# A change to a kernel

A Trainium2 kernel in raw Bass. Each change is traced through the code before it is run; then its result is given, and at the end why.

## The inputs

From the reference program:

~~~python
D_MODEL = 1024
BATCH = 1
SEQ = 1024
DEPTH = 1
DEC_BATCH = 8
DEC_SEQ = 4
PAST_LEN = 256
PAGE_SIZE = 128
HEAD_DIM = 64
W_FOX = D_MODEL // 4
W_NSA = D_MODEL // 4
W_HG = D_MODEL // 2
H_FOX = W_FOX // HEAD_DIM
H_NSA = W_NSA // HEAD_DIM
DK_HG = 128
DV_HG = 128
H_HG = W_HG // DV_HG
N_NSA_BRANCH_KV = 6
P_IN = 3 * W_FOX + H_FOX + W_NSA + N_NSA_BRANCH_KV * HEAD_DIM + 3 * H_NSA + 2 * H_HG * DK_HG + 2 * W_HG
Q_BLOCK = 128
FOX_FGATE_BIAS = 4.0
CMP_LEN = 32
CMP_STRIDE = 16
CMP_HIDDEN = 128
SLC_LEN = 64
SLC_TOPN = 16
N_LOCAL_FORCED = 2
WINDOW = 512
N_BUCKETS = 32
MAX_DIST = 128
HG_CHUNK = 64
N_EXPERTS = 16
N_GROUPS = 4
E_PER_GROUP = N_EXPERTS // N_GROUPS
TOPK = 2
D_EXPERT = 256
ALPHA = (2 * DEPTH) ** 0.25
BETA = (8 * DEPTH) ** -0.25
EPS = 1e-5
NEG = -1e30
BIG = 1e30
TINY = 1e-30
F32 = jnp.float32
kernel_name = 'hybrid_fox_nsa_hgrn2_grouped_moe_step'
~~~

The reference program's inputs, by name, type and shape:

~~~text
x_prompt: float32 [1, 1024, 1024]
x_sample: float32 [8, 4, 1024]
cache_fox_kv: float32 [1, 20, 128, 2, 4, 64]
cache_fox_logf: float32 [1, 20, 128, 4]
cache_nsa_kv: float32 [1, 20, 128, 4, 64]
state_nsa_win: float32 [1, 8, 256, 2, 64]
state_hgrn: float32 [1, 8, 4, 128, 128]
page_table: int32 [8, 2]
ln_in_g: float32 [1024]
ln_in_b: float32 [1024]
w_in: float32 [1, 1024, 3472]
b_in: float32 [1, 3472]
hg_lb_logits: float32 [1, 512]
hg_norm_g: float32 [1, 128]
nsa_cmp_w1: float32 [1, 2, 32, 64, 128]
nsa_cmp_w2: float32 [1, 2, 128, 64]
nsa_cmp_pe: float32 [1, 2, 32, 64]
rel_bias_table: float32 [32, 4]
w_out: float32 [1, 1024, 1024]
ln1_g: float32 [1, 1024]
ln1_b: float32 [1, 1024]
router_w: float32 [1024, 16]
router_bias: float32 [16]
exp_w1: float32 [1, 16, 1024, 256]
exp_w3: float32 [1, 16, 1024, 256]
exp_w2: float32 [1, 16, 256, 1024]
ln2_g: float32 [1, 1024]
ln2_b: float32 [1, 1024]
~~~

## The kernel

This version passes the check below. Parts that the changes do not touch are left out, as marked.

~~~python
import math
from contextlib import ExitStack
import numpy as np
import concourse.bass as bass
from concourse import mybir
F32 = mybir.dt.float32
I32 = mybir.dt.int32
ALU = mybir.AluOpType
ACT = mybir.ActivationFunctionType
AXX = mybir.AxisListType.X
P = 128
D = 1024
NC = D // P
# ... lines 14 to 16 left out
NTOK = SEQ + NS
NT = 9
# ... lines 19 to 22 left out
NE, FE = 16, 256
HR = 64
HALVES = NE + (2 * NTOK - NE) // HR
SEG = HALVES // 4
TILES = HALVES // 2
SLOTS = HALVES * HR
NLIM = -(-NTOK // HR)
assert HALVES == 4 * SEG
ALPHA = 2 ** 0.25
# ... lines 32 to 34 left out
TINY = 1e-30
# ... lines 36 to 55 left out
CONST = {}
def shape_constants():
# ... lines 58 to 73 left out
    q_of, bk = i // 32, i % 32
# ... lines 75 to 95 left out
    put("limits", np.tile(np.where(np.arange(NLIM) > 0, np.arange(NLIM) * float(HR), -1.0), (P, 1)))
    put("iota", np.tile(np.arange(P) * 1.0, (P, 1)))
    tokens = np.arange(NT)[None, :] * P + i[:, None]
    put("token_id", np.tile(np.where(tokens < NTOK, tokens, 0), (1, 2)))
    put("token", (np.arange(NT)[None, :] * P + i[:, None] < NTOK))
    put("logit_sum", (i[:, None] % 32 == np.arange(NE)[None, :]))
# ... lines 102 to 104 left out
    for n, m_ in enumerate(LEVELS):
# ... lines 106 to 118 left out
class Events:
    def __init__(self, nc, ctx, known):
        self.nc, self.ctx, self.known = nc, ctx, known
# ... lines 122 to 133 left out
class Engine:
# ... lines 135 to 138 left out
    def at(self, event):
        key, n = self.ev.known[event] if self.ev.known else ("counting", 1)
        return self.ev.sem(key), n
    def own(self):
        return self.ev.sem(self.last), self.ev.count[self.last]
    def done(self, *events):
        self.last = self.key
        return self.ev.add(self.key, 1, events)
# ... lines 147 to 162 left out
    def drained(self, ring, *events):
        return self.done(("drained", ring, self.jobs[ring]), *events)
def build(nc, t_in, t_out, known):
    ctx = ExitStack()
    with ctx:
        return program(nc, ctx, t_in, t_out, known)
def program(nc, ctx, I, O_, known):
    ev = Events(nc, ctx, known)
    arena = ctx.enter_context(nc.sbuf_tensor("arena", [P, 53200], F32))
    banks = {r: [ctx.enter_context(nc.psum_tensor(f"{r}{n}", [P, 512], F32))[:, :] for n in range(4)] for r in ("vec", "act")}
# ... lines 173 to 179 left out
        def take(self, n, *shape, dt=F32):
            a = arena[:, self.at:self.at + n]
            self.at += n
            assert self.at <= 53200, self.at
            if dt is not F32:
                a = a.bitcast(dt)
            if len(shape) == 1:
                a = a.rearrange("p (a b) -> p a b", a=shape[0])
            if len(shape) == 2:
                a = a.rearrange("p (a b c) -> p a b c", a=shape[0], b=shape[1])
            return a
# ... lines 191 to 194 left out
    C = {n: consts[:, a:a + w] for n, (a, w) in CONST.items()}
    ident, ones = C["ident"], C["ones"]
# ... lines 197 to 203 left out
    pt_sb, tabX = z.take(16, dt=I32), z.take(H)
# ... lines 205 to 223 left out
    b_v, lvmask, reset, bcol, ebl = z.take(512), z.take(1024, 8, dt=I32), z.take(NTOK), z.take(20), z.take(16)
# ... lines 225 to 247 left out
    S = [[z.take(1024) for _ in range(2)] for _ in range(2)]
# ... lines 249 to 259 left out
    zr = Zone(attention_end + NC * D)
    KC, VC, KCs, VCs, LFc = zr.take(64), zr.take(64), zr.take(120), zr.take(DB * 64, DB), zr.take(DB * NP * H, DB, NP)
    z = Zone(body + 4 * NTOK)
    X = z.take(NT * D, NT)
# ... lines 264 to 276 left out
    z.take(3 * NC * 512)
    Wd = Zone(body - 4 * NTOK).take(4 * 2 * D, 4, 2)
    rbias, rw = zr.take(NE), zr.take(NC * 32, NC)
    zk = Zone(53200 - DB * PAST)
    assert zr.at <= zk.at
    rs, csum = zr.take(NT * NE, NT), zr.take(10 * NE, 10)
    KK = zk.take(DB * PAST, DB, NP)
    rb, rm, r1, r2, slot = (zr.take(NT * NE, NT) for _ in range(5))
# ... lines 285 to 290 stand in the diff
    row_of, tile_of, row_token = zr.take(2 * NT), zr.take(2 * NT), zr.take(TILES, dt=I32)
    row_int, tile_int = zr.take(2 * NT, dt=I32), zr.take(2 * NT, dt=I32)
    zi, zx = Zone(z.at), Zone(z.at)
    in_row, in_tile = zi.take(2 * NT * HR, 2 * NT), zi.take(2 * NT * HALVES, 2 * NT)
    rcmp = zi.take(HALVES * NE, HALVES)
    hid, hT = [zx.take(FE) for _ in range(2)], [zx.take(2 * P, 2) for _ in range(2)]
    eb = [zx.take(FE) for _ in range(2)]
    xg = [X[:, n, :].rearrange("p (c n) -> p c n", c=NC) for n in range(4)]
    in_turn, before_it, upto = (zx.take(TILES * 8, TILES) for _ in range(3))
    in_place, ordered = zx.take(8 * P, 8), zx.take(8 * 40, 8, 5)
    marks = ordered.rearrange("p t v n -> p (t v n)")[:, 0:TILES * 8]
    turn_slot = zx.take(2 * NT)
    turn, over_turn, totals, starts = zx.take(2 * NT), zx.take(2 * NT), zx.take(TILES), zx.take(TILES)
    last_turn, place, place_tile, place_row = (zx.take(8) for _ in range(4))
    place_int, tile8_int, row8_int = (zx.take(8, dt=I32) for _ in range(3))
    order_int, order_c = zx.take(24, 3, dt=I32), zx.take(16, 2)
# ... lines 307 to 323 left out
    def unit_keys(kind, i):
        if kind == "cmp":
            return 0, min(8 * i + 7, NCMP), 1
        first = max(0, i - 4) if kind == "win" else 0
        return first * P, (i + 1 - first) * P, i + 1 - first
# ... lines 329 to 331 left out
    def score_chunks(i, kinds):
# ... lines 333 to 335 left out
        return [(j, a, min(512, unit_keys(kind, i)[1] - a)) for a in (0, 512) for j, kind in enumerate(kinds) if a < unit_keys(kind, i)[1]]
    def bias_pieces(h, i, kind, a, n):
        first, L, _ = unit_keys(kind, i)
# ... lines 339 to 367 left out
    def at_position(stream, j):
        return bass.ds(j + stream * SEG, 1)
    def load_gate_up(e, stream, expert, **only):
        slot, one = (stream + 1) % 4, bass.ds(expert, 1)
        for dst, src in ((Wgu[:, slot, :, 0:FE], I["exp_w1"]), (Wgu[:, slot, :, FE:], I["exp_w3"])):
            e.dma_start(dst, src[0, one].rearrange("e (c p) f -> p (e c) f", p=P), **only).then_inc(msem[f"gu{stream}_loaded"], 16)
    def load_down(e, stream, expert, **only):
        slot, one = (stream + 1) % 4, bass.ds(expert, 1)
        e.dma_start(Wd[:, slot], I["exp_w2"][0, one].rearrange("e (c p) f -> p (e c) f", p=P), **only).then_inc(msem[f"d{stream}_loaded"], 16)
    @block.sync
    def _(e):
        E = Engine(ev, e, "sync")
        xp, xs = I["x_prompt"][0], I["x_sample"].rearrange("b t d -> (b t) d")
        e.dma_start(onehot[0:33, :], I["bucket_rows"]).then_inc(*E.moved("bucket_in"))
        for t in range(NT):
            e.dma_start(X1[:rows(t), t, :], xp[t * P:(t + 1) * P] if t < 8 else xs).then_inc(*E.moved(f"x{t}_in"))
            if t == 2:
                e.dma_start(ident, I["consts"][:, 0:P]).then_inc(*E.moved("ident_in"))
                for n, name in enumerate(("ln_in_g", "ln_in_b")):
# ... lines 387 to 391 left out
        def load_w(k):
# ... lines 393 to 395 left out
            for a, c, n in ([w_blocks[0][x] for x in (1, 0, 2, 3)] if k == 0 else w_blocks[k]):
                e.dma_start(dst[:, :, a:a + n], w_view[:, :, c:c + n]).then_inc(*(E.moved(f"w{k % 2}_in", ("w_in", k)) if k else E.moved(f"first{a // P}_in", ("w_in", 0, a // P))))
# ... lines 398 to 441 left out
        def page_of(n):
            return bass.ds(e.value_load(pt_sb[0:1, n:n + 1], min_val=0, max_val=kvp.shape[0] - 1), 1)
# ... lines 444 to 471 left out
        e.dma_start(rw[:, :, 0:NE], I["router_w"].rearrange("(c p) n -> p c n", p=P)).then_inc(*E.moved("router_in"))
        e.dma_start(rbias, bcast(I["router_bias"], NE)).then_inc(*E.moved("router_in"))
# ... lines 474 to 500 left out
        load_gate_up(e, 0, 0)
        load_down(e, 0, 0)
        e.wait_ge(*E.at("x1 normalised"))
        e.dma_start(ln_g, bcast(I["ln2_g"][0], D)).then_inc(*E.moved("ln2_in"))
        e.dma_start(ln_b, bcast(I["ln2_b"][0], D)).then_inc(*E.moved("ln2_in"))
        e.wait_ge(*E.at("experts known"))
        def expert_at(stream, j):
            return e.value_load(ek_int[0:1, at_position(stream, j)], min_val=0, max_val=NE - 1)
# ... lines 509 to 515 stand in the diff
        def next_gate_up(j, p):
            first, second = ((stream, expert_at(stream, j), fresh_at(stream, j)) for stream in (p, 2 + p))
            e.wait_ge(msem["gu_filled"], 2 * j + p - 1)
            for stream, expert, fresh in (first, second):
                load_gate_up(e, stream, expert, cond=fresh)
        def next_down(j, p):
            first, second = ((stream, expert_at(stream, j), fresh_at(stream, j)) for stream in (p, 2 + p))
            e.wait_ge(msem["dn_filled"], 4 * j + 2 * p - 2)
            for stream, expert, fresh in (first, second):
                load_down(e, stream, expert, cond=fresh)
# ... lines 526 to 540 left out
    def _(e):
        E = Engine(ev, e, "tensor")
        E.banks = banks
        mm = e.matmul
# ... lines 545 to 552 left out
        def turn_normal(g):
            for t in GROUPS[g]:
                e.wait_ge(*E.at(("x normal", t)))
            for c in range(NC):
# ... lines 557 to 559 left out
                for n, t in enumerate(GROUPS[g]):
# ... lines 561 to 599 left out
        for n, piece in enumerate(pieces_of(0)):
# ... lines 601 to 689 left out
        def turn_sparse_keys(t):
# ... lines 691 to 693 left out
            for n, a in enumerate((0, 64, 256 if t % 2 else 192)):
# ... lines 695 to 749 left out
        def decay_rows(h):
            for g in range(2):
                e.wait_ge(*E.free("vec"))
                bk = E.bank("vec")
                for c in range(4):
                    lf = LF[:, 4 * g + c, h:h + 1].to_broadcast([P, P])
                    last = mm(bk[:, c * P:(c + 1) * P], lf, C["negtri"], start=True, stop=True)
                last.then_inc(*E.filled("vec"))
        def scores(d):
            h, i, kinds = PAIRS[d]
            for j, a, n in score_chunks(i, kinds):
                kind = kinds[j]
                first, L, nb = unit_keys(kind, i)
# ... lines 763 to 773 left out
        def transposes(d):
            h, i, kinds = PAIRS[d]
            e.wait_ge(*E.at(("probs", d)))
            for j, kind in enumerate(kinds):
# ... lines 778 to 785 left out
        def values(d):
# ... lines 787 to 797 left out
            else:
                bk = E.banks["summed"][0]
                first, L, nb = unit_keys("win", i)
# ... lines 801 to 866 left out
        def turn_sample_keys():
            e.wait_ge(*E.free("vec"))
            bk = E.bank("vec")
            for j, src in enumerate((fkv8[:NS, 0:P], fkv8[:NS, P:2 * P], nkvg8[:NS, 64:192], nkvg8[:NS, 256:384])):
# ... lines 871 to 888 left out
        def sample_biases():
# ... lines 890 to 893 left out
            mm(bk[:, 0:P], LFr[:, 0, :], C["negtri"], start=True, stop=True)
            mm(bk[:, P:2 * P], LFr[:, 0, :], C["negones"], start=True, stop=False)
            mm(bk[:, P:2 * P], LFr[:, 1, :], C["negtri"], start=False, stop=True)
            mm(bk[:, 2 * P:SK], LFr[:, 0, :], C["negones"][:, 0:NS], start=True, stop=False)
            mm(bk[:, 2 * P:SK], LFr[:, 1, :], C["negones"][:, 0:NS], start=False, stop=False)
            mm(bk[:, 2 * P:SK], LFn, C["s_negtri"], start=False, stop=True).then_inc(*E.filled("vec"))
            e.wait_ge(*E.free("vec"))
            bk = E.bank("vec")
            mm(bk[:, 0:SKC], TX, C["s_onehot"], start=True, stop=True).then_inc(*E.filled("vec"))
            e.wait_ge(*E.free("vec"))
            bk = E.bank("vec")
            mm(bk[:, 0:12], C["s_sel"][:NS, :], GT[:NS, 8, :], start=True, stop=True).then_inc(*E.filled("vec"))
# ... lines 906 to 1014 left out
        def sum_logits(g):
# ... lines 1016 to 1018 left out
            for n, t in enumerate(ROUTED[g]):
                last = mm(bk[:rows(t), n * NE:(n + 1) * NE], parts[:, n * P:n * P + rows(t)], C["logit_sum"], start=True, stop=True)
# ... lines 1021 to 1058 left out
        e.wait_ge(*E.at("choices"))
        e.wait_ge(*E.free("vec"))
        bk = E.bank("vec")
        n = NT * NE
        mm(bk[:, 0:n], C["before"], rm.rearrange("p t n -> p (t n)"), start=True, stop=False)
        mm(bk[:, 0:n], ones, csum[:, 0:NT, :].rearrange("p t n -> p (t n)"), start=False, stop=True)
        mm(bk[:, n:n + NE], ones, csum[:, NT, :], start=True, stop=True).then_inc(*E.filled("vec"))
        e.wait_ge(*E.free("vec"))
# ... lines 1067 to 1074 stand in the diff
        n = TILES * 8
        mm(order_bank[:, 0:n], C["before"], in_turn.rearrange("p k t -> p (k t)"), start=True, stop=False)
        mm(order_bank[:, 0:n], ones, before_it.rearrange("p k t -> p (k t)"), start=False, stop=True)
        mm(order_bank[:, n:n + TILES], ones, upto[:, :, 7], start=True, stop=True).then_inc(*E.done("turns summed"))
        def turn_rows(k, b, buffer):
            e.wait_ge(msem[f"x{b}_loaded"], 8 * k - 8 * b + 16)
            if after(k, 1):
                e.wait_ge(msem["xt_by_act"], k)
# ... lines 1083 to 1092 left out
        def gate_up(k, j, p):
# ... lines 1094 to 1099 left out
            for c in range(NC):
                for g in range(2):
                    o, slot = slice(HR * g, HR * g + HR), (2 * g + p + 1) % 4
                    last = mm(gu_bank[p][o], xgT[p][:, c, o], Wgu[:, slot, c, :], start=c == 0, stop=c == NC - 1)
            last.then_inc(msem["gu_filled"], 1)
        def down(k, j, p):
# ... lines 1106 to 1108 left out
            for half, done in enumerate(("y_left", "y_right")):
                e.wait_ge(msem[done], k + 1)
                for f in range(2):
                    for g in range(2):
                        o, slot = slice(HR * g, HR * g + HR), (2 * g + p + 1) % 4
# ... lines 1114 to 1118 left out
        e.wait_ge(*E.at("places known"))
        for t in range(8):
            last = mm(order_bank[:, 256:296], in_place[:, t, :], ordered[:, t].rearrange("p v n -> p (v n)"), start=t == 0, stop=t == 7)
        last.then_inc(*E.done("order known"))
# ... lines 1123 to 1141 left out
    def _(e):
        E = Engine(ev, e, "scalar")
        E.banks = banks
# ... lines 1145 to 1200 left out
        for n, piece in enumerate(pieces_of(0)):
# ... lines 1202 to 1300 left out
        for it in range(n + 3):
# ... lines 1302 to 1307 left out
            if 0 <= d < n:
                h, i, kinds = PAIRS[d]
                for j, kind in enumerate(kinds):
# ... lines 1311 to 1321 left out
            if it < n:
                h, i, kinds = PAIRS[it]
                for j, kind in enumerate(kinds):
                    _, L, _ = unit_keys(kind, i)
# ... lines 1326 to 1364 left out
        def router_exp(g):
# ... lines 1366 to 1370 left out
            last = act(rs[:, t:t + full, :], bk[:, 0:full * NE].rearrange("p (t n) -> p t n", n=NE), ACT.Exp, scale=-1.0)
            if full < n:
                last.then_inc(*E.done())
                last = act(rs[:NS, 8, :], bk[:NS, full * NE:n * NE], ACT.Exp, scale=-1.0)
# ... lines 1375 to 1417 left out
        e.wait_ge(*E.at("row tokens"))
# ... lines 1419 to 1425 left out
        def first_weighed(n):
            r, weight = (P, order_c[:, 0, n:n + 1]) if n < 8 else (NS, c12[:NS, 0, n:n + 1])
            e.wait_ge(*E.at(("gathered", n)))
            act(pair[n][0][:r], pair[n][0][:r], ACT.Copy, scale=weight).then_inc(*E.done(("first weighed", n)))
# ... lines 1430 to 1457 left out
    def _(e):
        E = Engine(ev, e, "vector")
        E.banks = banks
        tt, ts, stt, cp = e.tensor_tensor, e.tensor_scalar, e.scalar_tensor_tensor, e.tensor_copy
        def transposed(dst, tag, tiles=range(NT)):
            for t in tiles:
# ... lines 1464 to 1466 left out
                cp(dst[:, 0:4, t * P:t * P + r], bk.rearrange("p (c n) -> p c n", c=4)[:, :, 0:r]).then_inc(*E.drained("vec", tag))
        E.stage("ln0")
        e.memset(eps_col, EPS).then_inc(*E.done(("eps", 0)))
        e.memset(eps_out, EPS / ALPHA ** 2).then_inc(*E.done(("eps", 1)))
        e.memset(mv, 1.0).then_inc(*E.done())
        for g, tiles in enumerate(GROUPS):
# ... lines 1473 to 1485 left out
            ts(r, mv[:, tiles[0]:tiles[-1] + 1, 1], EPS, None, ALU.add).then_inc(*E.done(("variances", "ln0", g)))
            e.wait_ge(*E.at(("rstd", "ln0", g)))
            e.reciprocal(r, r).then_inc(*E.done())
            e.wait_ge(*E.own())
            for t in tiles:
                x, r = X1[:rows(t), t, :], rows(t)
                ts(x, x, mv[:r, t, 0:1], rstd[:r, t:t + 1], ALU.subtract, ALU.mult).then_inc(*E.done(("x normal", t)))
# ... lines 1493 to 1504 left out
        for c in range(0, NC, 2):
            e.wait_ge(*E.full("vec"))
            bk = E.job("vec")
            ts(xT[:, c, a:a + n], bk[:, 0:n], lncol[:, 0, c:c + 1], lncol[:, 1, c:c + 1], ALU.mult, ALU.add).then_inc(*E.drained("vec", "xT by vec"))
# ... lines 1509 to 1519 left out
        ts(bcolq[:, 1, :], bcolq[:, 0, :], -HD ** -0.5, None, ALU.mult).then_inc(*E.done())
        e.wait_ge(*E.own())
        ts(bcolq[:, 0, :], bcolq[:, 0, :], HD ** -0.5, None, ALU.mult).then_inc(*E.done("bcolq ready"))
# ... lines 1523 to 1525 left out
        for h in range(H):
# ... lines 1527 to 1531 left out
            stt(lev[0], hz, 0.0, ke, ALU.min, ALU.subtract).then_inc(*E.done())
# ... lines 1533 to 1545 left out
            cp(ebl[:, 0:8], skew(qe, P - 1, [P, 8])).then_inc(*E.done())
            cp(ebl[:, 8:16], skew(qe, SEQ + DS - 1, [DS, DB])).then_inc(*E.done(("ebl", h)))
# ... lines 1548 to 1553 left out
            for l in range(10):
# ... lines 1555 to 1564 left out
                if l == 1:
                    b_h = b_v[:, h * P:(h + 1) * P].unsqueeze(1)
                    for g in range(2):
                        e.wait_ge(*E.full("vec"))
                        bk = E.job("vec")
                        tt(V[:, 4 * g:4 * g + 4, :], bk.rearrange("p (c n) -> p c n", c=4), b_h.to_broadcast([P, 4, P]), ALU.add).then_inc(*E.drained("vec"))
# ... lines 1571 to 1588 left out
            tt(VM[:NS], vb, C["s_batch"][:NS].unsqueeze(2).to_broadcast([NS, DB, P]), ALU.mult).then_inc(*E.done(("VM", h)))
# ... lines 1590 to 1608 left out
            ts(hs, hs, 1.0, None, ALU.add).then_inc(*E.done())
            e.wait_ge(*E.own())
            e.reciprocal(hs, hs).then_inc(*E.done())
# ... lines 1612 to 1615 left out
            stt(oraw, oraw, bcol[:, 12:13], lev[1], ALU.mult, ALU.mult).then_inc(*E.done())
# ... lines 1617 to 1633 left out
        def pairs_of(bk, n, at):
            for kv in range(2):
                turned = bk[64 * kv:64 * kv + 64, 0:n].rearrange("p (w r two) -> p two r w", r=8, two=2)
                for odd in range(2):
                    last = cp(tokens2[64 * odd:64 * odd + 64, kv, :, at // 16:(at + n) // 16], turned[:, odd])
                    last.then_inc(*E.done(*([("pairs by vec", kv)] if odd else [])))
        def sparse_keys_turned(t):
# ... lines 1641 to 1643 left out
            cp(KT[64:128, 0, t * P:(t + 1) * P], bk[64:128, P:2 * P]).then_inc(*E.done())
            s = slice(0, 64) if t % 2 else slice(64, 128)
            cp(KW[s, t // 2 * P:(t // 2 + 1) * P], bk[s, 2 * P:3 * P]).then_inc(*E.drained("vec", "KT by vec"))
# ... lines 1647 to 1668 left out
        for src, dst in ((nkvg, tmp9[:, 0:8, :]), (nkvg8[:NS].rearrange("p (a n) -> p a n", a=1), tmp9[:NS, 8:9, :])):
            cp(dst[:, :, 0:4], src[:, :, 396:400]).then_inc(*E.done())
            cp(dst[:, :, 4:16], src[:, :, 384:396]).then_inc(*E.done("gate logits"))
        for k in range(2):
            cp(w2d[:, 64 * k:64 * k + 64], w2[:, 0, 0:64]).then_inc(*E.done())
# ... lines 1674 to 1676 left out
        stt(LF, tmp9[:, :, 0:4], 0.0, LF, ALU.min, ALU.subtract).then_inc(*E.done("LF ready"))
        ts(GT, GT, 1.0, None, ALU.add).then_inc(*E.done())
        e.memset(GI, 1.0).then_inc(*E.done())
        e.wait_ge(*E.own())
        for n, g in enumerate((1, 2, 0)):
            cp(skew(GI, n + 1, [16, 8], [4, H]), skew(GT, g, [12, 8], [3, H])).then_inc(*E.done())
        e.reciprocal(GT[:, 8, :], GT[:, 8, :]).then_inc(*E.done())
        def gelu_inner(kv):
# ... lines 1685 to 1688 left out
            cp(pc[:, kv:kv + 1], bk[:, 64:65]).then_inc(*E.done())
            e.wait_ge(*E.own())
            ts(x[:, 0:NCMP], bk[:, 0:NCMP], pc[:, kv:kv + 1], None, ALU.add).then_inc(*E.done())
            sampled = skew(bk, 66, [16, DB], [1, NCMPS])
            ts(x[:, NCMP:].rearrange("p (b n) -> p b n", b=DB), sampled, pc[:, kv:kv + 1], None, ALU.add).then_inc(*E.drained("vec"))
# ... lines 1694 to 1696 left out
            ts(u, u, 0.044715, 1.0, ALU.mult, ALU.add).then_inc(*E.done())
            e.wait_ge(*E.own())
            tt(u, u, x, ALU.mult).then_inc(*E.done(("gelu inner", kv)))
        def gelu_outer(kv):
# ... lines 1701 to 1703 left out
            ts(u, u, 1.0, None, ALU.add).then_inc(*E.done())
            e.wait_ge(*E.own())
            e.reciprocal(u, u).then_inc(*E.done())
            e.wait_ge(*E.own())
            tt(x, x, u, ALU.mult).then_inc(*E.done(("cmp hidden", kv)))
        def compressed_values():
            e.wait_ge(*E.full("vec"))
            bk = E.job("vec")
            cp(VC[:NCMP, :], bk[:NCMP, 0:64]).then_inc(*E.drained("vec"))
            e.wait_ge(*E.full("vec"))
            bk = E.job("vec")
            cp(VCs[:NCMPS], bk[:NCMPS].rearrange("p (b d) -> p b d", b=DB)).then_inc(*E.drained("vec", "VC ready"))
        E.stage("attn")
        def decay_rows(h):
            e.wait_ge(*E.own())
            c_ = cumf[h % 2]
            for g in range(2):
                e.wait_ge(*E.full("vec"))
                bk = E.job("vec")
                for c in range(4):
# ... lines 1724 to 1726 left out
                    i = ts(c_[:, n * P:(n + 1) * P], bk[:, c * P:(c + 1) * P], -1.0, carry, ALU.mult, ALU.add)
                    i.then_inc(*(E.done() if c < 3 else E.drained("vec", ("cumf", h))))
        def scores(d):
# ... lines 1730 to 1738 left out
            for j, a, n in score_chunks(i, kinds):
# ... lines 1740 to 1743 left out
                for x, (o, w, bias) in enumerate(pieces):
# ... lines 1745 to 1755 left out
        def normalise(d):
# ... lines 1757 to 1759 left out
            stt(sm_[:, 2:4], sm_[:, 0:2], TINY, skew(GI, 16 * i + 4 * h + 2 * (d % 2), [1, 2]), ALU.max, ALU.mult).then_inc(*E.done())
            e.wait_ge(*E.own())
            e.reciprocal(sm_[:, 2:4], sm_[:, 2:4]).then_inc(*E.done(("factors", d)))
            e.wait_ge(*E.own())
            for j, kind in enumerate(kinds):
                s = score_tiles(d)[j][:, 0:unit_keys(kind, i)[1]]
                ts(s, s, sm_[:, 2 + j:3 + j], None, ALU.mult).then_inc(*E.done(("probs", d)))
# ... lines 1767 to 1794 left out
        def sample_operands():
# ... lines 1796 to 1798 left out
            for h in range(H):
                s = slice(64 * (h % 2), 64 * (h % 2) + 64)
                q = QTs[:, h, :].rearrange("p (b q) -> p b q", q=DS)
                cp(skew(QSall[s, h // 2, :], 4 * h, [16, DB], [1, DS]), q[0:64]).then_inc(*E.done())
                for s in (slice(0, 64), slice(64, 128)):
                    cp(skew(QNall[s, :], 4 * h, [16, DB], [1, DS]), q[64:128]).then_inc(*E.done())
            e.wait_ge(*E.own())
            for c in range(2):
                cp(skew(QS[:, c, 0, :], 0, [64, DB // 2], [48, 2], [1, 16]), QSall[:, c, :].rearrange("p (b two r) -> p b two r", two=2, r=16)).then_inc(*E.done())
            cp(skew(QN[:, 0, :], 0, [64, DB // 2], [48, 2], [1, 16]), QNall.rearrange("p (b two r) -> p b two r", two=2, r=16)).then_inc(*E.done())
            bhq = "p (b h q) -> p b h q"
            for j in range(NP):
                cp(LFr[:, j, :].rearrange(bhq, b=DB, h=H), skew(LFc[:, 0, j, :], 0, [NP * H, DB], [1, H], [0, DS])).then_inc(*E.done())
            cp(LFn[:NS].rearrange(bhq, b=DB, h=H), skew(LF[:NS, 8, :], 0, [0, DB], [1, H], [0, DS])).then_inc(*E.done())
            tt(TX.rearrange(bhq, b=DB, h=H), skew(tabX, 0, [0, DB], [1, H], [0, DS]),
               C["s_expand"].rearrange(bhq, b=DB, h=H), ALU.mult).then_inc(*E.done("sample operands"))
        def sample_keys():
            e.wait_ge(*E.full("vec"))
            bk = E.job("vec")
            cp(KTn, bk[:, 0:P].rearrange("p (c n) -> p c n", c=4)).then_inc(*E.drained("vec", "sample keys"))
        def sample_biases():
            e.wait_ge(*E.full("vec"))
            bk = E.job("vec")
            tt(f_bias, bk[:, 0:SK], C["s_mask"][:, 0:SK], ALU.add).then_inc(*E.drained("vec"))
            e.wait_ge(*E.full("vec"))
            bk = E.job("vec")
            tt(s_bias, bk[:, 0:SKC], C["s_mask"], ALU.add).then_inc(*E.drained("vec"))
            e.wait_ge(*E.full("vec"))
            bk = E.job("vec")
            tt(sg.rearrange("p (g h) -> p g h", g=3), bk[:, 0:12].rearrange("p (h g) -> p g h", g=3),
               C["s_head"].unsqueeze(1).to_broadcast([P, 3, H]), ALU.mult).then_inc(*E.drained("vec"))
            e.wait_ge(*E.own())
            e.tensor_reduce(gsel[:, 0:3], sg.rearrange("p (g h) -> p g h", g=3), AXX, ALU.add).then_inc(*E.done())
        def sample_scores():
            e.wait_ge(*E.own())
            for k in range(4):
# ... lines 1835 to 1841 left out
                ts(sm[:, k:k + 1], sm[:, 4 + k:5 + k], -1.0, None, ALU.mult).then_inc(*E.done(("sample scores", k)))
        def sample_probs():
            for k in range(4):
                w = SK if k < 3 else NCMPS
                e.wait_ge(*E.at(("sample exp", k)))
                ts(ss[:, 4 + k:5 + k], ss[:, k:k + 1], TINY, None, ALU.max).then_inc(*E.done())
                e.wait_ge(*E.own())
                e.reciprocal(ss[:, 4 + k:5 + k], ss[:, 4 + k:5 + k]).then_inc(*E.done())
                e.wait_ge(*E.own())
                gate = None if k == 0 else gsel[:, (1, 2, 0)[k - 1]:(1, 2, 0)[k - 1] + 1]
                if k:
                    ins = ts(Ss[k][:, 0:w], Ss[k][:, 0:w], ss[:, 4 + k:5 + k], gate, ALU.mult, ALU.mult)
                else:
                    ins = ts(Ss[k][:, 0:w], Ss[k][:, 0:w], ss[:, 4 + k:5 + k], None, ALU.mult)
                ins.then_inc(*E.done(("sample probs", k)))
        def sample_sums():
            e.wait_ge(*E.full("vec"))
            bk = E.job("vec")
            cp(fox_sums, bk).then_inc(*E.drained("vec"))
            e.wait_ge(*E.full("vec"))
            bk = E.job("vec")
            cp(sparse_sums, bk[:, 0:P]).then_inc(*E.drained("vec", "sample sums"))
        def sample_outputs():
            e.wait_ge(*E.full("vec"))
            bk = E.job("vec")
            for h in range(H):
                s = slice(64 * (h % 2), 64 * (h % 2) + 64)
                src = skew(bk[s, :], P * (h // 2) + 4 * h, [2 * P, 2], [32, 4], [1, DS])
                ins = cp(oTs[0:64, h, :].rearrange("p (a b q) -> p a b q", a=2, q=DS), src)
# ... lines 1871 to 1873 left out
            for h in range(H):
                for n in range(2):
                    src = skew(bk[64 * n:64 * n + 64, :], 4 * h, [32, 4], [1, DS])
                    ins = cp(oTs[64:128, h, 16 * n:16 * n + 16].rearrange("p (b q) -> p b q", q=DS), src)
                    ins.then_inc(*(E.done() if h < 3 or n == 0 else E.drained("vec", "sample attention done")))
        def add_residual(t, half):
# ... lines 1880 to 1884 left out
            stt(x, x, ALPHA, bk[:r], ALU.mult, ALU.add).then_inc(*E.drained("vec"))
            e.wait_ge(*E.own())
            e.bn_stats(stats[:r, t, 6 * half:6 * half + 6], x).then_inc(*E.done())
        def add_sample_residual():
# ... lines 1889 to 1891 left out
            for g in range(4):
                x = X[:NS, 8, 256 * g:256 * g + 256]
                stt(x, x, ALPHA, bk[32 * g:32 * g + 32, 0:256], ALU.mult, ALU.add).then_inc(*(E.done() if g < 3 else E.drained("vec")))
# ... lines 1895 to 1897 left out
        def normalise_tile(tag, t, name, eps):
# ... lines 1899 to 1902 left out
            ts(rstd[:r, t:t + 1], mv[:r, t, 1:2], eps, None, ALU.add).then_inc(*E.done(("variance", tag, t)))
            e.wait_ge(*E.at(f"{tag}_in"))
            stt(x, x, mv[:r, t, 0:1], ln_g[:r], ALU.subtract, ALU.mult).then_inc(*E.done())
            e.wait_ge(*E.own())
            if t == 7:
                transposed(x1T, ("x1T by vec", 8), [8])
                e.wait_ge(*E.at(("deviation", tag, t)))
                e.reciprocal(rstd[:, 7:8], rstd[:, 7:8]).then_inc(*E.done())
# ... lines 1911 to 1913 left out
            stt(x, x, rstd[:r, t:t + 1], ln_b[:r], ALU.mult, ALU.add).then_inc(*E.done((name, t)))
        def step(ins, *ev_):
            ins.then_inc(*E.done(*ev_))
            e.wait_ge(*E.own())
        def first_best(scores_, n, best, out):
            w = [P, scores_.shape[1], n]
            step(e.tensor_reduce(best, scores_, AXX, ALU.max))
            step(tt(out, scores_, best.unsqueeze(2).to_broadcast(w), ALU.is_equal))
            step(tt(out, out, C["iota16"][:, 0:n].unsqueeze(1).to_broadcast(w), ALU.mult))
            step(e.tensor_reduce(best, out, AXX, ALU.min))
            step(tt(out, out, best.unsqueeze(2).to_broadcast(w), ALU.is_equal))
        def route(tiles):
            o, n = slice(tiles[0], tiles[-1] + 1), len(tiles)
            b3 = [P, n, NE]
            s_, b_, m_, g_, gm_, t_ = rs[:, o], rb[:, o], rm[:, o], rg[:, o], rgm[:, o], rt1[:, o]
            e.wait_ge(*E.at(("router exp", ROUTED.index(tiles))))
            step(ts(s_, s_, 1.0, None, ALU.add))
            step(e.reciprocal(s_, s_))
            step(tt(b_, s_, rbias.unsqueeze(1).to_broadcast(b3), ALU.add))
            pairs = b_.rearrange("p t (g j k) -> p (t g) j k", g=4, j=2)
            high, both = (x.rearrange("p t (g j k) -> p k (t g) j", g=4, j=2) for x in (m_, r1[:, o]))
# ... lines 1935 to 1941 left out
            step(ts(gm_, gm_, -2 * MASKED, MASKED, ALU.mult, ALU.add))
            limit = gm_.rearrange("p t g -> p (t g)").unsqueeze(2).to_broadcast([P, 4 * n, 4])
            b4 = b_.rearrange("p t (g j) -> p (t g) j", g=4)
            step(tt(b4, b4, limit, ALU.min))
            first_best(b_, NE, t_, r1[:, o])
            step(stt(b_, r1[:, o], 2 * MASKED, b_, ALU.mult, ALU.add))
            first_best(b_, NE, t_, r2[:, o])
            if 8 in tiles:
                valid = C["token"][:, 8:9].to_broadcast([P, NE])
                for r in (r1, r2):
                    step(tt(r[:, 8], r[:, 8], valid, ALU.mult))
            step(tt(m_, r1[:, o], r2[:, o], ALU.add))
# ... lines 1954 to 1956 left out
        for t in SERVED:
            if t == 3:
                e.memset(rs, 0.0).then_inc(*E.done())
                e.memset(rw[:, :, NE:], 0.0).then_inc(*E.done("router zeros"))
# ... lines 1961 to 1990 left out
        transposed(x1T, ("x1T by vec", 7), [7])
        route(ROUTED[2])
        b3 = [P, NT, NE]
        e.wait_ge(*E.full("vec"))
        bk = E.job("vec")
        step(cp(cnt, bk[:, NT * NE:(NT + 1) * NE]))
        big = [P, NE, NLIM]
        over = rcmp.rearrange("p q n -> p (q n)")[:, 0:NE * NLIM].rearrange("p (n t) -> p n t", n=NE)
# ... lines 1999 to 2009 stand in the diff
        e.wait_ge(*E.own())
        for n, r in enumerate((r1, r2)):
            step(tt(rb, r, slot, ALU.mult))
            step(e.tensor_reduce(s12[:, n, :], rb, AXX, ALU.add))
        s18 = s12.rearrange("p n t -> p (n t)")
        i18 = s_int.rearrange("p n t -> p (n t)")
        step(cp(i18, s18))
        for dst, whole, op, by in ((tile_of, tile_int, ALU.logical_shift_right, 6), (row_of, row_int, ALU.bitwise_and, HR - 1)):
            step(ts(whole, i18, by, None, op))
            step(cp(dst, whole))
        for n in range(2):
            x = slice(n * NT, (n + 1) * NT)
            for dst, width, at in ((in_tile, HALVES, tile_of), (in_row, HR, row_of)):
                w = [P, NT, width]
                step(tt(dst[:, x], C["iota"][:, 0:width].unsqueeze(1).to_broadcast(w), at[:, x].unsqueeze(2).to_broadcast(w), ALU.is_equal))
# ... lines 2025 to 2035 stand in the diff
        step(stt(turn, tile_of, 2.0, over_turn, ALU.mult, ALU.add))
        for limit, less in ((2 * SEG, 2 * SEG + 1), (3 * SEG, 2 * SEG - 1)):
            step(ts(over_turn, tile_of, float(limit), -float(less), ALU.is_ge, ALU.mult))
            step(tt(turn, turn, over_turn, ALU.add))
        step(tt(last_turn, turn[:, 0:8], turn[:, NT:NT + 8], ALU.max))
        e.memset(marks, 1.0).then_inc(*E.done())
        e.wait_ge(*E.own())
        e.memset(skew(marks, 0, [8, TILES]), 0.0).then_inc(*E.done())
        step(ts(over_turn, tile_of, 2.0 * SEG, float(HR), ALU.is_ge, ALU.mult))
        step(stt(over_turn, turn, float(P), over_turn, ALU.mult, ALU.add))
        step(tt(turn_slot, over_turn, row_of, ALU.add))
        step(cp(i18, turn_slot))
        slots = turn_slot.rearrange("p (n t) -> p n t", n=2)
        w = [P, TILES, 8]
# ... lines 2050 to 2062 stand in the diff
                e.wait_ge(msem["gu_filled"], k - 1)
            cp(xgT[b][:, 4:8, :], xt_bank[1].rearrange("p (c n) -> p c n", c=4)).then_inc(msem["xt_by_vec"], 1)
        def silu(k, b):
            g, u = gu_bank[b][:, 0:FE], gu_bank[b][:, FE:]
            e.wait_ge(msem["exp_done"], k + 1)
            ts(eb[b], eb[b], 1.0, None, ALU.add).then_inc(msem["silu_steps"], 1)
            e.wait_ge(msem["silu_steps"], 3 * k + 1)
            e.reciprocal(eb[b], eb[b]).then_inc(msem["silu_steps"], 1)
            e.wait_ge(msem["silu_steps"], 3 * k + 2)
# ... lines 2072 to 2074 left out
        def output(k, b, buffer):
# ... lines 2076 to 2078 left out
            for half, done in enumerate(("y_left", "y_right")):
                e.wait_ge(msem["dn_filled"], 2 * k + 1 + half)
                stt(ysb[b][:, half, :], rows_[:, half * 512:half * 512 + 512], ALPHA, dn_bank[half], ALU.mult, ALU.add).then_inc(msem[done], 1)
        def places():
            w = [P, TILES, 8]
            e.wait_ge(*E.at("turns summed"))
            step(cp(totals, order_bank[:, TILES * 8:TILES * 9]))
            step(e.tensor_tensor_scan(starts, ones[:, 0:TILES], totals, 0.0, ALU.mult, ALU.add))
            step(tt(starts, starts, totals, ALU.subtract))
            step(tt(before_it, order_bank[:, 0:TILES * 8].rearrange("p (k t) -> p k t", t=8), starts.unsqueeze(2).to_broadcast(w), ALU.add))
            step(tt(before_it, before_it, in_turn, ALU.mult))
            step(e.tensor_reduce(place, before_it.rearrange("p k t -> p t k"), AXX, ALU.add))
            step(cp(place_int, place))
            step(ts(tile8_int, place_int, 7, None, ALU.logical_shift_right))
            step(ts(row8_int, place_int, P - 1, None, ALU.bitwise_and))
            step(cp(place_tile, tile8_int))
            step(cp(place_row, row8_int))
            w = [P, 8, P]
            step(tt(in_place, C["iota"].unsqueeze(1).to_broadcast(w), place_row.unsqueeze(2).to_broadcast(w), ALU.is_equal))
            w = [P, 8, 8]
            for v, column in enumerate((C["token_id"], slots[:, 0], slots[:, 1], c12[:, 0], c12[:, 1])):
                step(tt(ordered[:, :, v, :], C["iota"][:, 0:8].unsqueeze(1).to_broadcast(w), place_tile.unsqueeze(2).to_broadcast(w), ALU.is_equal))
                step(tt(ordered[:, :, v, :], ordered[:, :, v, :], column[:, 0:8].unsqueeze(2).to_broadcast(w), ALU.mult))
            E.ev.at["places known"] = (E.key, E.ev.count[E.key])
# ... lines 2103 to 2105 left out
        def weighed_sum(n):
            r, a, b = operands(n)
            weight = order_c[:, 1, n:n + 1] if n < 8 else c12[:NS, 1, n:n + 1]
            e.wait_ge(*E.at(("gathered", n)))
            e.wait_ge(*E.at(("first weighed", n)))
            step(stt(b, b, weight, a, ALU.mult, ALU.add))
# ... lines 2112 to 2115 left out
        def norm(n):
            r, a, b = operands(n)
            if n == 0:
                e.wait_ge(*E.at("ln2_in"))
            step(stt(b, b, mv[:r, n, 0:1], ln_g[:r], ALU.subtract, ALU.mult))
            e.wait_ge(*E.at(("deviation", n)))
            step(e.reciprocal(rstd[:r, n:n + 1], rstd[:r, n:n + 1]))
            step(stt(b, b, rstd[:r, n:n + 1], ln_b[:r], ALU.mult, ALU.add), ("y normalised", n))
        def finish(n):
            if n:
                norm(n - 1)
# ... lines 2127 to 2132 stand in the diff
        step(cp(order_int, order_bank[:, 256:280].rearrange("p (v n) -> p v n", v=3)))
        step(cp(order_c, order_bank[:, 280:296].rearrange("p (v n) -> p v n", v=2)), "order ready")
        def two_tiles(i, odd):
            for b in range(2):
                k = 2 * i + 1 + b
                rows_turned(k + 1, b)
                if isinstance(k, int) and k >= FIRST + 2:
                    finish(k - FIRST - 2)
# ... lines 2141 to 2160 left out
    def _(e):
        E = Engine(ev, e, "gpsimd")
        tt = e.tensor_tensor
# ... lines 2164 to 2201 left out
        for d, (h, i, kinds) in enumerate(PAIRS):
            if d % 16 == 0:
                if h == 0:
                    e.wait_ge(*E.at(("cumf", h)))
                    tt(foxdiag[h % 2], cumf[h % 2].rearrange("p (t k) -> p t k", t=8), C["diagmask"].unsqueeze(1).to_broadcast([P, 8, P]), ALU.add).then_inc(*E.done(("foxdiag", h)))
            if d % 16 == 9 and h + 1 < H:
                e.wait_ge(*E.at(("cumf", h + 1)))
                tt(foxdiag[(h + 1) % 2], cumf[(h + 1) % 2].rearrange("p (t k) -> p t k", t=8), C["diagmask"].unsqueeze(1).to_broadcast([P, 8, P]), ALU.add).then_inc(*E.done(("foxdiag", h + 1)))
# ... lines 2210 to 2219 left out
        def fetch(k):
            e.indirect_dma_start(xg[k % 4].rearrange("p c n -> p (c n)"), None, x1_rows,
                                 bass.IndirectOffsetOnAxis(ap=row_token[:, k % 2 * SEG + k // 2:k % 2 * SEG + k // 2 + 1], axis=0)).then_inc(msem[f"x{k % 2}_loaded"], 16)
# ... lines 2223 to 2236 left out
        e.wait_ge(*E.at("row tokens"))
# ... lines 2238 to 2270 left out
def kernel(**inputs):
# ... lines 2272 to 2276 left out
    known = None
    for _ in range(2):
        nc = bacc.Bacc("TRN2", target_bir_lowering=False, num_devices=1)
        t_in = {n: nc.dram_tensor(f"in_{n}", a.shape, mybir.dt.from_np(a.dtype), kind="ExternalInput").ap() for n, a in arrays.items()}
        t_out = {n: nc.dram_tensor(f"out_{n}", s, F32, kind="ExternalOutput").ap() for n, s in OUTPUTS}
        known = build(nc, t_in, t_out, known)
    r = run_bass_kernel_spmd(nc, [{f"in_{n}": a for n, a in arrays.items()}], core_ids=[0])
    return tuple(r.results[0][f"out_{n}"] for n, _ in OUTPUTS)
~~~

## The check

Each version is built for the chip and then run in the instruction-level simulator with its race detector on. The run must end, and the outputs must be finite and agree with the reference within bounds. A version can fail by a data race, a semaphore race, a deadlock, NaN or inf, wrong values, a read of memory that it has not written, or a refusal by the build. The simulator fills memory that was never written with NaN and refuses most reads of bytes that still belong to an earlier tile.

## Change 1, to the kernel above

~~~diff
--- before.py
+++ after.py
@@ -285,6 +285,7 @@
     rg, rgm, rt1, rt2 = zr.take(NT * 4, NT), zr.take(NT * 4, NT), zr.take(NT), zr.take(NT)
     parts = zr.take(512)
     cnt, ntl, cum = zr.take(NE), zr.take(NE), zr.take(NE)
+    ek_first, ek_first_int = zr.take(4), zr.take(4, dt=I32)
     ek, change = zr.take(HALVES), zr.take(HALVES)
     c12, s12 = zr.take(2 * NT, 2), zr.take(2 * NT, 2)
     s_int, ek_int, change_int = zr.take(2 * NT, 2, dt=I32), zr.take(HALVES, dt=I32), zr.take(HALVES, dt=I32)
@@ -509,7 +510,7 @@
         def fresh_at(stream, j):
             return e.value_load(change_int[0:1, at_position(stream, j)], min_val=0, max_val=1)
         for stream in (2, 1, 3):
-            expert = expert_at(stream, 0)
+            expert = e.value_load(ek_first_int[0:1, stream:stream + 1], min_val=0, max_val=NE - 1)
             load_gate_up(e, stream, expert)
             load_down(e, stream, expert)
         e.wait_ge(*E.at("changes known"))
@@ -1067,8 +1068,7 @@
         bk = E.bank("vec")
         for x in range(2 * NT):
             e.wait_ge(*E.at(("rows placed", x // NT)))
-            for g in range(2):
-                last = mm(bk[HR * g:HR * g + HR, 0:TILES], in_row[:, x, :], in_tile[:, x, TILES * g:TILES * (g + 1)], start=x == 0, stop=x == 2 * NT - 1)
+            last = mm(bk[0:HR, 0:HALVES], in_row[:, x, :], in_tile[:, x, :], start=x == 0, stop=x == 2 * NT - 1)
         last.then_inc(*E.filled("vec"))
         e.wait_ge(*E.emptied("act"))
         e.wait_ge(*E.at("turns counted"))
@@ -1999,11 +1999,12 @@
         step(tt(over, cnt.unsqueeze(2).to_broadcast(big), C["limits"].unsqueeze(1).to_broadcast(big), ALU.is_gt))
         step(e.tensor_reduce(ntl, over, AXX, ALU.add))
         step(e.tensor_tensor_scan(cum, ones[:, 0:NE], ntl, 0.0, ALU.mult, ALU.add))
-        tn = [P, HALVES, NE]
-        step(tt(rcmp, cum.unsqueeze(1).to_broadcast(tn), C["iota"][:, 0:HALVES].unsqueeze(2).to_broadcast(tn), ALU.is_le))
-        step(e.tensor_reduce(ek, rcmp, AXX, ALU.add))
-        step(ts(ek, ek, NE - 1.0, None, ALU.min))
-        step(cp(ek_int, ek), "experts known")
+        starts4 = C["iota"][:, 0:HALVES].rearrange("p (g j) -> p g j", g=4)[:, :, 0]
+        first = [P, 4, NE]
+        step(tt(rcmp[:, 0:4], cum.unsqueeze(1).to_broadcast(first), starts4.unsqueeze(2).to_broadcast(first), ALU.is_le))
+        step(e.tensor_reduce(ek_first, rcmp[:, 0:4], AXX, ALU.add))
+        step(ts(ek_first, ek_first, NE - 1.0, None, ALU.min))
+        step(cp(ek_first_int, ek_first), "experts known")
         step(tt(cnt, cum, ntl, ALU.subtract))
         step(ts(cnt, cnt, float(HR), None, ALU.mult))
         tt(slot, bk[:, 0:NT * NE].rearrange("p (t n) -> p t n", n=NE), cnt.unsqueeze(1).to_broadcast(b3), ALU.add).then_inc(*E.drained("vec"))
@@ -2025,11 +2026,11 @@
                 if dst is in_tile:
                     step(tt(dst[:, x], dst[:, x], C["token_id"][:, x].unsqueeze(2).to_broadcast(w), ALU.mult))
             E.ev.at[("rows placed", n)] = (E.key, E.ev.count[E.key])
-        step(tt(change[:, 1:], ek[:, 1:], ek[:, 0:HALVES - 1], ALU.not_equal))
-        step(cp(change_int[:, 1:], change[:, 1:]), "changes known")
         e.wait_ge(*E.full("vec"))
         bk = E.job("vec")
-        cp(row_token, bk[:, 0:TILES]).then_inc(*E.drained("vec", "row tokens"))
+        cp(row_token[0:HR], bk[0:HR, 0:TILES]).then_inc(*E.done())
+        cp(row_token[HR:P], bk[0:HR, TILES:HALVES]).then_inc(*E.drained("vec", "row tokens"))
+        e.wait_ge(*E.own())
         for n in ("hidden_done", "ht_done", "y_left", "y_right"):
             e.sem_inc(msem[n], 1)
         step(ts(over_turn, tile_of, float(SEG), 1.0 - 2 * SEG, ALU.is_ge, ALU.mult))
@@ -2050,13 +2051,13 @@
         step(tt(in_turn, C["iota"][:, 0:TILES].unsqueeze(2).to_broadcast(w), last_turn.unsqueeze(1).to_broadcast(w), ALU.is_equal))
         step(e.tensor_tensor_scan(upto.rearrange("p k t -> p (k t)"), marks, in_turn.rearrange("p k t -> p (k t)"), 0.0, ALU.mult, ALU.add))
         step(tt(before_it, upto, in_turn, ALU.subtract), "turns counted")
-        for n, r in enumerate((r1, r2)):
-            step(tt(rb, r, rs, ALU.mult))
-            step(e.tensor_reduce(c12[:, n, :], rb, AXX, ALU.add))
-        step(tt(rt1, c12[:, 0, :], c12[:, 1, :], ALU.add))
-        step(ts(rt1, rt1, TINY, None, ALU.max))
-        step(e.reciprocal(rt1, rt1))
-        step(stt(c12, c12, 1 / ALPHA, rt1.unsqueeze(1).to_broadcast([P, 2, NT]), ALU.mult, ALU.mult), "weights known")
+        tn = [P, HALVES, NE]
+        step(tt(rcmp, cum.unsqueeze(1).to_broadcast(tn), C["iota"][:, 0:HALVES].unsqueeze(2).to_broadcast(tn), ALU.is_le))
+        step(e.tensor_reduce(ek, rcmp, AXX, ALU.add))
+        step(ts(ek, ek, NE - 1.0, None, ALU.min))
+        step(cp(ek_int, ek))
+        step(tt(change[:, 1:], ek[:, 1:], ek[:, 0:HALVES - 1], ALU.not_equal))
+        step(cp(change_int[:, 1:], change[:, 1:]), "changes known")
         def rows_turned(k, b):
             e.wait_ge(msem["xt_filled"], 2 * k + 2)
             if after(k, 2):
@@ -2127,6 +2128,13 @@
             weighed_sum(n)
         rows_turned(0, 0)
         rows_turned(1, 1)
+        for n, r in enumerate((r1, r2)):
+            step(tt(rb, r, rs, ALU.mult))
+            step(e.tensor_reduce(c12[:, n, :], rb, AXX, ALU.add))
+        step(tt(rt1, c12[:, 0, :], c12[:, 1, :], ALU.add))
+        step(ts(rt1, rt1, TINY, None, ALU.max))
+        step(e.reciprocal(rt1, rt1))
+        step(stt(c12, c12, 1 / ALPHA, rt1.unsqueeze(1).to_broadcast([P, 2, NT]), ALU.mult, ALU.mult), "weights known")
         places()
         silu(0, 0)
         e.wait_ge(*E.at("order known"))
~~~

### Trace

1. The diff, hunk by hunk.
 - Allocation: `ek_first` and `ek_first_int`, 4 words each from `zr`.
 - Sync: the first expert of streams 2, 1, 3 is loaded from `ek_first_int` instead of `ek_int`.
 - Tensor: the row-placing matmuls become one per `x`, output `bk[0:HR, 0:HALVES]`, a "vec" bank.
 - Vector, "experts known": a four-column count into `rcmp[:, 0:4]`, `ek_first`, `ek_first_int`; the full `ek` is removed here.
 - Vector, "row tokens": two copies into `row_token` halves, then a wait on `E.own()`; `change` leaves.
 - Vector, after "turns counted": the full `rcmp`, `ek`, `ek_int`, `change`, `change_int` arrive; the weights leave.
 - Vector, after `rows_turned(1, 1)`: the weights on `rb`, `rs`, `c12`, `rt1` arrive.

2. Constants. NTOK is 1024 + 32 = 1056. HALVES = 16 + 2096 // 64 = 16 + 32 = 48, so SEG = 12, TILES = 24, NLIM = 17, and `HALVES == 4 * SEG` holds. The growth in `zr` is 8 words, too small to need a sum.

3. Does sync read the right expert? `starts4` takes column 0 of each group of 12, so iota 0, 12, 24, 36. For stream 2 the count of `cum <= 24` is what `ek` at position 24 held, since `at_position(2, 0)` is 24. The clamp to 15 and the int copy follow, and that copy carries "experts known", for which sync waits before `value_load`. All four words are written first. Closed.

4. Can `rcmp[:, 0:4]` damage `over`? `over` occupies the first 272 words of `rcmp`, and `tensor_reduce(ntl, over, ...)` reads it inside a `step`, which waits for completion. The scan into `cum` is also a `step`. The small compare therefore starts after both. `cum` is only read afterwards (`cnt = cum - ntl` writes `cnt`), so it is still whole when the full compare runs. Closed.

5. Row-placing matmuls. Stationary `in_row[:, x, :]` is 128 by 64, moving `in_tile[:, x, :]` is 128 by 48, output 64 partitions by 48 fp32, 192 bytes of a bank. x = 0 starts the group, x = 9 first meets `("rows placed", 1)`, x = 17 stops it. Half h lands in column h. Earlier group g = 1 put half 24 + t on partitions 64 to 127, column t. The new copies put columns 0:24 on rows 0 to 63 and 24:48 on rows 64 to 127, which is the same table. The second copy reads partitions from 0 and writes from 64, both quadrant starts, a shift that `QSall` copies in this kernel also use; one PSUM input with SBUF output is legal by the Trainium skill's PSUM page. "row tokens" sits on the second copy, and VectorE's queue is described there as strict FIFO with both increments on the same counting semaphore, so the first copy is counted as well. Closed on the printed lines.

6. Sync now meets "changes known" later. The vector steps up to it wait only for `E.own()` and for the row matmuls, whose inputs come from the earlier `("rows placed", n)`. The tensor wait for "turns counted" comes after `E.filled("vec")` for those rows. No cycle shows. The lines 526 to 540 and the scalar and gpsimd waits on "weights known", if any, are left out.

7. Where do the moved full-size writes land? `zi` and `zx` are both `Zone(z.at)` with the same start. In words from that start:
 - `zi`: `in_row` 18 × 64 = 1152, so 0 to 1152; `in_tile` 18 × 48 = 864, so 1152 to 2016; `rcmp` 48 × 16 = 768, so 2016 to 2784.
 - `zx`: `hid` 512, `hT` 512, `eb` 512, so 0 to 1536; `in_turn` 1536 to 1728; `before_it` 1728 to 1920; `upto` 1920 to 2112; `in_place` 2112 to 3136.
 `rcmp` and `upto` share words 2016 to 2112, 96 words. `in_place` also lies under `rcmp`, but it is written later in `places()` by the same engine after completed steps.

8. Who still reads `upto` when `rcmp` is written? The vector engine does `step(tt(before_it, upto, in_turn, ALU.subtract), "turns counted")`, and its own read is complete there. Tensor does `e.wait_ge(*E.at("turns counted"))` and then three matmuls, the last being `mm(order_bank[:, n:n + TILES], ones, upto[:, :, 7], ...).then_inc(*E.done("turns summed"))`. It reads word 1920 + 8k + 7: k = 0 gives 1927, k = 11 gives 2015, k = 12 gives 2023, k = 23 gives 2111. So twelve of its 24 columns lie within `rcmp`.

9. Does anything hold the vector engine until that read is over? Immediately after "turns counted" comes `step(tt(rcmp, cum..., ALU.is_le))`. `step` waits only on `E.own()`, the vector engine's own count, already satisfied. The first vector wait on "turns summed" is in `places()`, after `rows_turned(0, 0)`, `rows_turned(1, 1)` and the weights. The same event releases both the tensor read and the vector write, and the Trainium skill's architecture page says the engines run in parallel, ordered only by semaphores. The access pair is therefore unordered.

10. Did the earlier position avoid this? Full `rcmp` was formerly produced and reduced before `upto` was first written, on the same engine with a completed `step` each, so no cross-engine reader of `upto` existed yet. The move creates the pair.

11. Consequence in values: if the compare runs ahead, `totals` for turns 12 to 23 become sums of 0/1 comparison flags, spoiling `starts` and the token order. That is a possible second symptom that depends on timing; the missing order does not.

12. Remaining place: the weights after `rows_turned(1, 1)` write `rb`, `rt1`, `c12` in `zr`, and `places()` reads `c12` afterwards on the same engine through `step`. No fault shows.

13. Weighing: the expert numbers, row table and weights hold up. The overlap of `rcmp` with `upto` at words 2016 to 2112, written by vector while tensor may read, is unordered on every schedule, so a race detector should report it before any wrong output is compared. The forecast is a data race between the full `rcmp` compare and the matmul on `upto[:, :, 7]`.

Verdict before the run: it fails with a data race (chance of passing: 4 in 100).

### Result

The version failed with a data race.

~~~text
RaceCondition: Single-core race (core 0)
READ(arena) without proper synchronization with prior op WRITE(arena) which is DVE instruction #1512, but this READ is only synchronized with DVE instructions through #1511.
Prior Instruction I-10933 : DVE TensorTensor wait:S[p5_by_vector]>=281 out=[dt.float32@arena_set+45957:[[53200, 128], [1, 768]]] in=[dt.float32@arena_set+52799:[[53200, 128], [0, 48], [1, 16]], dt.float32@arena_set+1691:[[53200, 128], [1, 48], [0, 16]]] op=AluOpType.is_le  update:S[p5_by_vector]++1
Current Instruction I-6324 :  PE Matmult out=[dt.float32@act3_set+192:[[512, 128], [1, 24]]] in=[dt.float32@arena_set+45868:[[53200, 128], [8, 24]], dt.float32@arena_set+128:[[53200, 128], [1, 128]]] start_tensor_calc=True stop_tensor_calc=True tile_size=(128, 128) tile_position=(0, 0)  update:S[p5_by_tensor]++1
~~~

## Trying a fix

Steps 7 to 9 found it: DVE I-10933 is the full `rcmp` compare at arena 45957, 768 words; PE I-6324 reads `upto[:, :, 7]` from 45868 with step 8. The compare can be ordered by a wait on "turns summed"; `zr` has no room for another 768 words.

~~~diff
--- before.py
+++ after.py
@@ -2052,4 +2052,5 @@
         step(e.tensor_tensor_scan(upto.rearrange("p k t -> p (k t)"), marks, in_turn.rearrange("p k t -> p (k t)"), 0.0, ALU.mult, ALU.add))
         step(tt(before_it, upto, in_turn, ALU.subtract), "turns counted")
+        e.wait_ge(*E.at("turns summed"))
         tn = [P, HALVES, NE]
         step(tt(rcmp, cum.unsqueeze(1).to_broadcast(tn), C["iota"][:, 0:HALVES].unsqueeze(2).to_broadcast(tn), ALU.is_le))
~~~

"turns summed" sits on the last matmul that reads `upto`, so the compare now follows every such read. Between "turns counted" and that matmul the tensor engine needs nothing later from vector on printed lines, so no cycle shows. No storage or count changes. The remaining risk is in left-out scalar or gpsimd waits on the later "weights known" or "changes known", or another race that this report hid; success is likely. Chance of passing: 82 in 100.

The patched version passed the check.

The run confirms that the wait on "turns summed" cures the race and closes no cycle with left-out waits; it was in the simulator, not on a chip. The patch keeps every part of the change and gives up the overlap of the full compare with the summing matmuls. The wait in `places()` is now redundant. The moved block could perhaps stand behind that one instead (not run), but "changes known" would then come later still.

## Why change 1 failed

The rule is the Trainium skill's architecture page's: engines are ordered only by semaphores. `step` waits on `E.own()`, which orders the vector engine with itself alone. In the kernel before change 1 the full `rcmp` lines were completed and reduced before `upto` was first written, so no other engine could yet be reading `upto` in the shared words.

On a chip `totals` for turns 12 to 23 could likewise be summed from flags (not run).

The trace in hindsight. Steps 7 to 9 decided it: the zone sum, the reader `upto[:, :, 7]`, and the missing wait. The addresses confirm the sum: 45957 minus 2016 gives a zone start of 43941, and 43941 + 1920 + 7 is 45868, the matmul's printed start. Column k = 11 falls at 45956, one word short of `rcmp`; k = 12 at 45964 is inside, so twelve columns are shared, as step 8 says.

The failing run settles that the detector counts this pair. Steps 5 and 6 leaned partly on left-out lines: the engine's semaphore key, and possible waits on "weights known". The patched version passed with both as they stand, in the simulator only. Wrong totals, step 11, were not shown.

To carry over. When a scratch write is moved past an event that releases another engine, work out from the offsets which other tiles cover the same words, and check that semaphores order the released engine's accesses to those words before the write.
